# Transformer trunk with gMLP, retention and windowed-attention mixers, feed-forward and gating

A Trainium2 kernel in raw Bass, and a series of changes to it. Each change is traced through the code, then its result is given.

`plan_schedule` builds one list of events, and the tensor, scalar, vector and GpSimd programs each walk that list in the same order, while the SP program issues the loads and stores. Weights arrive in pieces through three `raw` buffers; the scalar engine rounds each piece into `w_hi`, the vector engine subtracts to get `w_lo`, and `mm3` sums three products of the high and low parts in PSUM. A "T" event transposes a row tile of the activations into two `banks`, and `split_T` divides the result into `h_hi` and `h_lo`. The engines are ordered by hand-placed semaphores, whose awaited counts are mostly computed from an event's position in the schedule or from the layer, tile and piece indices.

## The inputs

The reference program's inputs, by name, type and shape:

~~~text
x: float32 [1, 512, 1024]
p: float32 [2, 1, 512, 256]
norm_mix_pre: float32 [2, 1024]
w_in: float32 [2, 1024, 2688]
gmlp_ln_w: float32 [2, 256]
gmlp_ln_b: float32 [2, 256]
gmlp_ws: float32 [2, 4, 128, 128]
gmlp_bs: float32 [2, 4, 128]
ret_gn_w: float32 [2, 384]
attn_sinks: float32 [2, 6]
w_out: float32 [2, 1024, 1024]
norm_mix_post: float32 [2, 1024]
norm_ffn_pre: float32 [2, 1024]
w_ffn_in: float32 [2, 1024, 5632]
w_ffn_out: float32 [2, 2816, 1024]
norm_ffn_post: float32 [2, 1024]
w_ple_gate: float32 [2, 1024, 1024]
w_ple_proj: float32 [2, 256, 1024]
ple_norm: float32 [2, 1024]
~~~

## The kernel

This version passes the check below. Parts that the changes do not touch are left out, as marked.

~~~python
import numpy as np
import concourse.bass as bass
from concourse import mybir
F32 = mybir.dt.float32
F32R = mybir.dt.float32r
BF16 = mybir.dt.bfloat16
I32 = mybir.dt.int32
ALU = mybir.AluOpType
ACT = mybir.ActivationFunctionType
AX = mybir.AxisListType
P = 128
D = 1024
S = 512
TILES = S // P
KD = D // P
HD = 64
A_HEADS = 4
B_HEADS = 6
C_HEADS = 6
BW = B_HEADS * HD
AW = A_HEADS * HD
FF = 2816
FCH = FF // P
PLE = 256
EPS = 1e-6
NEG = -1e30
SLOTS = 3
RAWS = 3
PIECE = 1024
GROUPS = {
# ... lines 31 to 38 left out
GNAMES = list(GROUPS)
def plan_strips():
    strips = []
    for g, (_, width) in GROUPS.items():
        n = 1 if width == 256 else 2
        strips += [("in", g, i) for i in range(n)]
    strips += [("out", None, i) for i in (3, 2, 1, 0)]
    strips += [("ffn", None, j) for j in range(FCH)]
    strips += [("fo", None, i) for i in range(FCH // 2)]
    strips += [("ple", None, 0)]
    strips += [("gate", None, i) for i in range(4)]
    return strips
STRIPS = plan_strips()
NS = len(STRIPS)
SIDX = {s: i for i, s in enumerate(STRIPS)}
def plan_mixers():
    at = {}
    def put(u, *e):
        at.setdefault(u, []).append(e)
# ... lines 58 to 71 left out
def plan_schedule(depth):
# ... lines 73 to 77 left out
    def add(*e, lay=None):
        ev.append((layer if lay is None else lay, e))
    def mm(strip, m, lay=None):
        add("mm", strip, m, lay=lay)
    def close(strip):
        add("conv", SIDX[strip] + SLOTS)
    def tail(pair, renew, after):
        lay = layer + (after == "mix")
        for m in range(TILES):
            mm(pair[0], m)
            if m >= 1:
                add(*renew, m - 1)
            if m >= 2 and after != "mix":
                add("T", after, m - 2, lay=lay)
            if m >= 1 and after == "ffn":
                add("pre", after, m - 1, lay=lay)
            if m == TILES - 1:
                close(pair[0])
            mm(pair[1], m)
            if m >= 1 and after == "mix" and lay < depth:
                add("T", after, m - 1, lay=lay)
                if m < TILES - 1:
                    add("pre", after, m - 1, lay=lay)
    add("T", "mix", 0)
    add("conv", 0)
    add("pre", "mix", 0)
    for layer in range(depth):
        if layer == 0:
            mm(ins[0], 0)
            add("T", "mix", 1)
            add("conv", 1)
            add("pre", "mix", 1)
            mm(ins[0], 1)
            add("T", "mix", 2)
            add("T", "mix", 3)
            add("conv", 2)
            add("pre", "mix", 2)
            mm(ins[0], 2)
            add("pre", "mix", 3)
            mm(ins[1], 0)
            mm(ins[1], 1)
            mm(ins[0], 3)
            close(ins[0])
        at = plan_mixers()
        u = 4
        for s in ins[1:]:
            for m in range(TILES):
                if u >= 6:
                    mm(s, m)
# ... lines 127 to 151 left out
        add("T", "ffn", 2)
        add("pre", "ffn", 3)
        mm(f[1], 0)
        add("T", "ffn", 3)
# ... lines 156 to 188 left out
        if nxt < depth:
# ... lines 190 to 193 left out
            add("T", "mix", 3, lay=nxt)
            add("pre", "mix", 2, lay=nxt)
            add("pre", "mix", 3, lay=nxt)
            mm(ins[0], 2, nxt)
            mm(ins[1], 0, nxt)
            mm(ins[1], 1, nxt)
            mm(ins[0], 3, nxt)
            add("conv", SIDX[ins[0]] + SLOTS, lay=nxt)
        else:
            add("gated", 3)
    return ev
ACT_EVAC = ["ckv", "cq", "bv", "a", "bg"]
DVE_EVAC = ["bk", "bq"]
POSTS = ["mix", "ffn", "ple"]
TSTAGES = ["mix", "ffn", "gate"]
def small_tables():
    f = np.float32
    pos = np.arange(S, dtype=f)
    def angles(half, theta):
        inv = (1.0 / (f(theta) ** (np.arange(half, dtype=f) / f(half)))).astype(f)
        a = (pos[:, None] * inv[None, :]).astype(f).reshape(TILES, P, half).transpose(1, 0, 2)
        return np.cos(a).astype(f).reshape(P, -1), np.sin(a).astype(f).reshape(P, -1)
    rc, rs = angles(HD // 2, 10000.0)
    sc, ss = angles(HD // 8, 500000.0)
    i = np.arange(P)
    lower_t = (i[:, None] <= i[None, :]).astype(f)
    later = (i[None, :] > i[:, None]).astype(np.int32)
    g = np.log(1.0 - 2.0 ** (-5.0 - np.arange(B_HEADS, dtype=np.float64)))
    ages = np.arange(S).reshape(TILES, P).T[:, :, None] + 1.0
    qs = np.exp(ages * g).reshape(P, TILES * B_HEADS)
    ks = (np.exp(-ages * g) * HD ** -0.5).reshape(P, TILES * B_HEADS)
    table = np.concatenate([np.eye(P), rc, rs, sc, ss, lower_t, qs, ks], 1)
    return np.ascontiguousarray(table.astype(f)), later
TABLE_COLS = {}
_at = 0
for _n, _w in (("ident", P), ("rcos", 128), ("rsin", 128), ("scos", 32), ("ssin", 32), ("lowT", P),
               ("qs", TILES * B_HEADS), ("ks", TILES * B_HEADS)):
    TABLE_COLS[_n] = (_at, _at + _w)
    _at += _w
TABLE_W = _at
def build_trunk(nc, depth, x_in, p_t, pre_mix, w_in, ln_w, ln_b, ws_t, bs_t, gn_w, sinks, w_out,
                post_mix, pre_ffn, w_ffn_in, w_ffn_out, post_ffn, w_gate, w_ple, ple_norm,
                table, later, out):
    KB = 1024
    BASE = (nc.sbuf_base + 31) // 32 * 32
    def place(name, shape, dt, kb):
        return nc.alloc_sbuf_tensor_at(name, shape, dt, offset=BASE + int(kb * KB))
# ... lines 241 to 244 left out
    mid_lo = place("mid_lo", [P, FCH, S], F32R, 92)
    raw = [place(f"raw{i}", [P, PIECE], F32, 136 + 4 * i) for i in range(RAWS)]
    w_hi = [place(f"w_hi{i}", [P, 2 * PIECE], F32R, 148 + 8 * i) for i in range(SLOTS)]
    w_lo = [place(f"w_lo{i}", [P, 2 * PIECE], F32R, 172 + 8 * i) for i in range(SLOTS)]
# ... lines 249 to 296 left out
    def T_(name):
        a, b = TABLE_COLS[name]
        return tab[:, a:b]
    tiny_at = [0]
    def small(n):
        a = tiny_at[0]
        tiny_at[0] += n
        return tiny[:, a:a + n]
# ... lines 305 to 329 left out
    banks = [nc.alloc_psum_tensor(f"bank{i}", [P, 512], F32) for i in range(8)]
    sems = {}
    def sem(name):
        sems[name] = nc.alloc_semaphore(name)
        return sems[name]
    x_loaded = [sem(f"x_loaded{m}") for m in range(TILES)]
    raw_loaded = [sem(f"raw_loaded{i}") for i in range(RAWS)]
    table_loaded = sem("table_loaded")
    ident_loaded = sem("ident_loaded")
    consts_loaded = sem("consts_loaded")
    params_loaded = sem("params_loaded")
    ws_loaded = sem("ws_loaded")
    post_w_loaded = sem("post_w_loaded")
    pre_w_loaded = sem("pre_w_loaded")
    mix_col_loaded = sem("mix_col_loaded")
    ple_w_loaded = sem("ple_w_loaded")
    p_loaded = sem("p_loaded")
    stored = sem("stored")
    first_raw = [sem(f"first_raw{i}") for i in range(2)]
    first_hi = sem("first_hi")
    first_lo = sem("first_lo")
    hi_ready = sem("hi_ready")
    lo_ready = sem("lo_ready")
    mm_done = sem("mm_done")
    x_T = sem("x_T")
    h_hi_ready = sem("h_hi_ready")
    h_lo_ready = sem("h_lo_ready")
    post_sq = sem("post_sq")
    post_r = sem("post_r")
    x_new = sem("x_new")
    ple_ready = sem("ple_ready")
    pre_sq = sem("pre_sq")
    pre_r = sem("pre_r")
    xn_ready = sem("xn_ready")
    evac_act = sem("evac_act")
    evac_dve = sem("evac_dve")
# ... lines 366 to 419 left out
    schedule = plan_schedule(depth)
    order_mm = {(layer, *e[1:]): i for i, (layer, e) in enumerate(
        [entry for entry in schedule if entry[1][0] == "mm"])}
    last_use = {layer * NS + SIDX[strip]: i for (layer, strip, _), i in order_mm.items()}
# ... lines 424 to 427 left out
    def y_count(layer, e):
        return len(order_yT) - order_yT[::-1].index((layer, e))
    order_T = [(layer, *e[1:]) for layer, e in schedule if e[0] == "T"]
    def t_count(layer, stage, m, half=1):
        return 2 * order_T.index((layer, stage, m)) + half + 1
    order_post = [(layer, *e[1:]) for layer, e in schedule if e[0] == "post"]
    def post_count(layer, stage, m):
        return order_post.index((layer, stage, m)) + 1
    def post_used(n):
        layer, stage, m = order_post[n - 1]
        if stage == "ple":
            return ple_ready, layer * TILES + m + 1
        return x_new, x_count(layer, stage, m)
    def x_count(layer, stage, m):
        return layer * 3 * TILES + TSTAGES.index(stage) * TILES + m + 1
    def pre_count(layer, stage, m):
        return layer * 2 * TILES + (TILES if stage == "ffn" else 0) + m + 1
    def xn_count(layer, m):
        return layer * TILES + m + 1
    def mm_count(layer, strip, m):
        return order_mm[(layer, strip, m)] + 1
    def used_count(g):
        return last_use[g] + 1
    def group_final(gname):
        n = 1 if GROUPS[gname][1] == 256 else 2
        return ("in", gname, n - 1)
    def evac(layer, gname, m):
        if gname in ACT_EVAC:
            return evac_act, layer * 4 * len(ACT_EVAC) + 4 * ACT_EVAC.index(gname) + m + 1
        return evac_dve, layer * 4 * len(DVE_EVAC) + 4 * DVE_EVAC.index(gname) + m + 1
    def pieces(g):
        layer, (kind, name, i) = g // NS, STRIPS[g % NS]
        def view(w, k0, kn, c0, cn):
            return w[layer, k0 * P:(k0 + kn) * P, c0:c0 + cn].rearrange("(k p) c -> p k c", p=P)
        if kind == "in":
            c0, width = GROUPS[name]
            kn = KD // (1 if width == 256 else 2)
            return [view(w_in, i * kn + j * kn // 2, kn // 2, c0, width) for j in range(2)]
        if kind == "ffn":
            return [view(w_ffn_in, 0, KD, j * FF + i * P, P) for j in range(2)]
        w = {"out": w_out, "fo": w_ffn_out, "gate": w_gate, "ple": w_ple}[kind]
        return [view(w, 2 * i + j, 1, 0, D) for j in range(2)]
    def piece_size(g):
        kind, name, _ = STRIPS[g % NS]
        return GROUPS[name][1] * (4 if GROUPS[name][1] == 256 else 2) if kind == "in" else PIECE
    QUARTERS = [slice(q * D // 4, (q + 1) * D // 4) for q in range(4)]
    def ends(layer, m):
        return layer == depth - 1 and m == TILES - 1
    def in_parts(g, j):
        kind, name, i = STRIPS[g % NS]
        n = piece_size(g)
        if kind == "out" and 2 <= 2 * i + j < 5:
            return [(slice(0, n), gn_col[:, 2 * i + j - 2:2 * i + j - 1])]
        if kind != "in":
            return [(slice(0, n), None)]
        width = GROUPS[name][1]
        kn = n // width
        k0 = (i * 2 + j) * kn
        return [(slice(k * width, (k + 1) * width), mix_col[:, k0 + k:k0 + k + 1]) for k in range(kn)]
    def swa_bank(c, g):
        return banks[4 + 2 * (c % 2) + g]
    def ret_y_bank(c):
        return banks[7] if c < TILES - 1 else banks[5]
    with nc.Block() as block:
        @block.sync
        def _(sp):
            def load_x(m):
                sp.dma_start(x[:, m, :], x_in[m * P:(m + 1) * P, :]).then_inc(x_loaded[m], 16)
            sp.dma_start(tab[:, 0:P], table[:, 0:P]).then_inc(ident_loaded, 16)
            load_x(0)
            sp.dma_start(mix_col[:], pre_mix[0]).then_inc(mix_col_loaded, 16)
            for g in range(depth * NS):
# ... lines 500 to 514 left out
                if s == SIDX[("ffn", None, 6)]:
                    sp.wait_ge(x_new, x_count(layer, "mix", 3))
                    sp.dma_start(post_w[:], post_ffn[layer:layer + 1, :].partition_broadcast(P)).then_inc(post_w_loaded, 16)
                if s == SIDX[("ple", None, 0)]:
                    sp.wait_ge(mm_done, used_count(layer * NS + SIDX[("fo", None, 5)]))
                    sp.dma_start(ple_w[:], ple_norm[layer:layer + 1, :].partition_broadcast(P)).then_inc(ple_w_loaded, 16)
                    if layer + 1 < depth:
                        sp.dma_start(mix_col[:], pre_mix[layer + 1]).then_inc(mix_col_loaded, 16)
                    sp.dma_start(p_raw[:], p_t[layer].rearrange("(k p) t -> p k t", p=P)).then_inc(p_loaded, 16)
                n = piece_size(g)
                for j, view in enumerate(pieces(g)):
                    q = 2 * g + j
                    if q >= RAWS:
                        sp.wait_ge(lo_ready, q - RAWS + 1)
                    dst = raw[q % RAWS][:, 0:n].rearrange("p (k c) -> p k c", k=view.shape[1])
                    if q < 2:
                        sp.dma_start(dst[:, 0:2, :], view[:, 0:2, :]).then_inc(first_raw[q], 16)
                        sp.dma_start(dst[:, 2:4, :], view[:, 2:4, :]).then_inc(raw_loaded[q], 16)
                    else:
                        sp.dma_start(dst, view).then_inc(raw_loaded[q % RAWS], 16)
                    if q == 1:
                        load_x(1)
                    if q == 2:
                        load_x(2)
                        sp.dma_start(tab[:, P:TABLE_W], table[:, P:TABLE_W]).then_inc(table_loaded, 16)
                        load_x(3)
                        sp.dma_start(later_m[:], later).then_inc(consts_loaded, 16)
            for m in range(TILES - 1):
                sp.wait_ge(x_new, x_count(depth - 1, "gate", m))
                sp.dma_start(out[m * P:(m + 1) * P, :], x[:, m, :]).then_inc(stored, 16)
            for q, cols in enumerate(QUARTERS):
                sp.wait_ge(last_x, q + 1)
                sp.dma_start(out[S - P:S, cols], x[:, TILES - 1, cols]).then_inc(stored, 16)
            sp.wait_ge(stored, 16 * (TILES - 1 + len(QUARTERS)))
        @block.tensor
        def _(pe):
            def mm3(out_ap, a_hi, a_lo, b_hi, b_lo, start, stop):
                pe.matmul(out_ap, a_hi, b_hi, start=start, stop=False, skip_group_check=True)
                pe.matmul(out_ap, a_hi, b_lo, start=False, stop=False, skip_group_check=True)
                return pe.matmul(out_ap, a_lo, b_hi, start=False, stop=stop, skip_group_check=True)
            def ts(m):
                return slice(m * P, (m + 1) * P)
            def mm_in(layer, g, strip, m):
                _, name, i = strip
                width = GROUPS[name][1]
                n = 1 if width == 256 else 2
                kn = KD // n
                if i == 0:
                    gi = GNAMES.index(name)
                    if gi:
                        pe.wait_ge(*evac(layer, GNAMES[gi - 1], m))
                    else:
                        pe.wait_ge(h_lo_ready, t_count(layer, "mix", m))
                hi = w_hi[g % SLOTS][:, 0:kn * width].rearrange("p (k c) -> p k c", k=kn)
                lo = w_lo[g % SLOTS][:, 0:kn * width].rearrange("p (k c) -> p k c", k=kn)
                for k in range(kn):
                    if g == 0 and k % 4 < 3:
                        pe.wait_ge(first_lo, k - k // 4 + 1)
                    elif g == 0:
                        pe.wait_ge(lo_ready, k // 4 + 1)
                    elif k % (kn // 2) == 0:
                        pe.wait_ge(lo_ready, 2 * g + 1 + k // (kn // 2))
                    kk = i * kn + k
                    last = mm3(banks[m][:, 0:width], h_hi[:, kk, ts(m)], h_lo[:, kk, ts(m)],
                               hi[:, k, :], lo[:, k, :], kk == 0, kk == KD - 1)
                return last
            def mm_rows(a_hi, a_lo, k0, g, m, first, final):
                for k in range(2):
                    for half in range(2):
                        c = slice(k * D + half * 512, k * D + half * 512 + 512)
                        last = mm3(banks[2 * m + half][:, :], a_hi[:, k0 + k, ts(m)], a_lo[:, k0 + k, ts(m)],
                                   w_hi[g % SLOTS][:, c], w_lo[g % SLOTS][:, c],
                                   first and k == 0, final and k == 1)
                return last
            def mm_end(g):
                for half in range(2):
                    for k in range(2):
                        c = slice(k * D + half * 512, k * D + half * 512 + 512)
                        last = mm3(banks[2 * (TILES - 1) + half][:, :], h_hi[:, KD - 2 + k, ts(TILES - 1)],
                                   h_lo[:, KD - 2 + k, ts(TILES - 1)], w_hi[g % SLOTS][:, c], w_lo[g % SLOTS][:, c],
                                   False, k == 1)
                    if half == 0:
                        last.then_inc(last_half, 1)
                return last
            def mm_ffn(layer, g, strip, m):
                j = strip[2]
                cols = slice(0, S) if m is None else slice(m * S // 2, (m + 1) * S // 2)
                for part in range(2):
                    for k in range(KD):
                        c = slice(part * PIECE + k * P, part * PIECE + (k + 1) * P)
                        last = mm3(banks[2 * (j % 4) + part][:, cols], w_hi[g % SLOTS][:, c],
                                   w_lo[g % SLOTS][:, c], h_hi[:, k, cols], h_lo[:, k, cols],
                                   k == 0, k == KD - 1)
                return last
            def block_of(layer, strip, m):
                g = layer * NS + SIDX[strip]
                kind, _, i = strip
                if kind != "in":
                    pe.wait_ge(lo_ready, 2 * (g + 1))
                if kind == "in":
                    last = mm_in(layer, g, strip, m)
# ... lines 616 to 645 left out
                else:
                    if i == 0:
                        pe.wait_ge(ple_ready, layer * TILES + m + 1)
                    if i == 3 and ends(layer, m):
                        last = mm_end(g)
                    else:
                        last = mm_rows(h_hi, h_lo, 2 * i, g, m, i == 0, i == 3)
                last.then_inc(mm_done, 1)
            def transposes(layer, stage, m):
                src = x[:, m, :]
                if stage == "gate":
                    pe.wait_ge(x_new, x_count(layer, "ffn", m))
                elif stage == "mix" and layer == 0:
                    pe.wait_ge(x_loaded[m], 16)
                elif stage == "mix":
# ... lines 661 to 671 left out
            def rows(g):
                return slice(HD * g, HD * (g + 1))
            pe.wait_ge(ident_loaded, 16)
            for layer, e in schedule:
# ... lines 676 to 738 left out
                elif kind == "ret_T":
# ... lines 740 to 744 left out
                    else:
                        pe.wait_ge(y_lo_ready, y_count(layer, ("swa_yT", 2)))
                    for i, src in enumerate((bk, bq)):
                        for j in range(3):
                            last = pe.transpose(banks[4 + i][:, j * P:(j + 1) * P],
# ... lines 750 to 760 left out
                elif kind == "ret_o":
# ... lines 762 to 766 left out
                    for j in range(3):
# ... lines 768 to 770 left out
                        for g in range(2):
                            cols = slice(j * P + g * HD, j * P + (g + 1) * HD)
                            last = pe.matmul(banks[4][:, cols], scm[:, g, j, :], bv[:, c, cols],
                                             start=(c == 0), stop=True, skip_group_check=True)
                    last.then_inc(ret_o, 1)
# ... lines 776 to 792 left out
                elif kind == "gmlp_mix":
# ... lines 794 to 796 left out
                    for hh in range(A_HEADS):
                        col = (hh % 2) * TILES * HD
                        last = pe.matmul(banks[6 + hh // 2][:, col:col + TILES * HD], wsT[:, hh, :],
                                         vn[:, :, hh * HD:(hh + 1) * HD], start=True, stop=True,
                                         skip_group_check=True)
# ... lines 802 to 808 left out
                        last.then_inc(y_T, 1)
        @block.scalar
        def _(act):
            def y_split(layer, e, bank, dst):
                n = y_count(layer, e)
                act.wait_ge(y_T, n)
                act.activation(dst, bank, ACT.Copy).then_inc(y_hi_ready, 1)
            def conv(g):
                if g >= depth * NS:
                    return
                n = piece_size(g)
                if g >= SLOTS:
                    act.wait_ge(mm_done, used_count(g - SLOTS))
                for j in range(2):
                    q = 2 * g + j
                    if q < 2:
                        act.wait_ge(first_raw[q], 16)
                    else:
                        act.wait_ge(raw_loaded[q % RAWS], 16 * (q // RAWS + 1))
                    if j == 0 and g % NS == 0:
                        act.wait_ge(mix_col_loaded, 16 * (g // NS + 1))
                    if j == 0 and STRIPS[g % NS] == ("out", None, 2):
                        act.wait_ge(params_loaded, 16 * 5 * (g // NS + 1))
                    for i, (cols, col) in enumerate(in_parts(g, j)):
                        if q < 2 and i:
                            last.then_inc(first_hi, 1)
                        if q < 2 and i == 2:
                            act.wait_ge(raw_loaded[q], 16)
                        last = act.activation(w_hi[g % SLOTS][:, j * n + cols.start:j * n + cols.stop],
                                              raw[q % RAWS][:, cols], ACT.Copy,
                                              scale=1.0 if col is None else col)
                    last.then_inc(hi_ready, 1)
            squares = [0, 0]
            def after_squares():
                if squares[0]:
                    act.wait_ge(pre_sq, squares[0])
                if squares[1]:
                    act.wait_ge(post_sq, squares[1])
            def pre(layer, stage, m):
                n = pre_count(layer, stage, m)
                if layer == 0 and stage == "mix":
                    act.wait_ge(x_loaded[m], 16)
                elif stage == "mix":
# ... lines 852 to 860 left out
            def split_T(layer, stage, m):
                for half in range(2):
                    dst = h_hi[:, 4 * half:4 * half + 4, m * P:(m + 1) * P]
                    act.wait_ge(x_T, t_count(layer, stage, m, half))
                    src = banks[2 * m + half][:, :].rearrange("p (k t) -> p k t", k=4)
                    act.activation(dst, src, ACT.Copy).then_inc(h_hi_ready, 1)
            for layer, e in schedule:
                kind = e[0]
                if kind == "conv":
                    conv(layer * NS + e[1])
                elif kind == "T":
                    split_T(layer, e[1], e[2])
                elif kind == "post":
# ... lines 874 to 884 left out
                    act.activation(junk[:, 512:D], banks[2 * m + 1][:, :], ACT.Square, scale=D ** -0.5,
                                   accum_out=ss_post[n % 2][:, 1:2]).then_inc(post_sq, 1)
                    if stage == "ffn" and m == 0:
                        act.wait_ge(p_loaded, 16 * (layer + 1))
                        act.activation(p_hi[:], p_raw[:], ACT.Copy).then_inc(p_hi_ready, 1)
                elif kind == "pre":
                    pre(layer, e[1], e[2])
                elif kind == "gated":
                    m = e[1]
# ... lines 894 to 897 left out
                    if ends(layer, m):
                        for q, cols in enumerate(QUARTERS):
                            if q == 0:
                                act.wait_ge(last_half, 1)
                            if q == 2:
                                act.wait_ge(mm_done, mm_count(layer, ("gate", None, 3), m))
                            act.activation(sig[:, cols], banks[2 * m + q // 2][:, (q % 2) * 256:(q % 2 + 1) * 256],
                                           ACT.Sigmoid).then_inc(last_sig, 1)
                        continue
# ... lines 907 to 1005 left out
        def _(pool):
            steps = [0]
            def step(ins):
                steps[0] += 1
                ins.then_inc(pool_step, 1)
                pool.wait_ge(pool_step, steps[0])
# ... lines 1012 to 1014 left out
            pool.wait_ge(pool_init, 3)
            def pre(layer, stage, m):
                n = pre_count(layer, stage, m)
                pool.wait_ge(pre_sq, n)
                if stage == "ffn" and xn_count(layer, m) > 2:
                    pool.wait_ge(xn_ready, xn_count(layer, m) - 2)
                if n > 1:
# ... lines 1022 to 1026 left out
                if stage == "mix":
                    h = slice(m * B_HEADS, (m + 1) * B_HEADS)
                    pool.wait_ge(pre_r, n)
                    if n == 1:
                        pool.wait_ge(table_loaded, 16)
                    pool.tensor_scalar(s_v[m], T_("ks")[:, h], r_mix[m], r_mix[m], ALU.mult, ALU.mult)
                    step(pool.tensor_scalar(s_o[m], T_("qs")[:, h], r_mix[m], None, ALU.mult))
            for layer, e in schedule:
                kind = e[0]
                if kind == "post":
# ... lines 1037 to 1044 left out
                    pool.tensor_tensor(r_post[n % 2], t_post, half_neg[:, 0:1], ALU.pow).then_inc(post_r, 1)
                elif kind == "pre":
                    pre(layer, e[1], e[2])
                elif kind == "swa_cur" and e[1] == 0:
                    if layer:
                        pool.wait_ge(x_new, x_count(layer - 1, "ffn", 3))
                    pool.memset(state[:], 0.0).then_inc(state_zero, 1)
                    pool.wait_ge(ws_loaded, 16 * (layer + 1))
                    pool.affine_select(out=wsT[:], in_=wsT[:], compare_op=ALU.is_ge, fill=0.0, base=0,
                                       pattern=[[0, A_HEADS], [1, P]],
                                       channel_multiplier=-1).then_inc(ws_ready, 1)
                elif kind == "mm" and e[1] == group_final("bv"):
                    m = e[2]
                    pool.wait_ge(v_summed, layer * TILES + m + 1)
# ... lines 1059 to 1103 left out
        def _(dve):
            counts = {}
            def done(ins, signal):
                counts[signal.name] = counts.get(signal.name, 0) + 1
                ins.then_inc(signal, 1)
                return signal, counts[signal.name]
            def landed(token):
                if token:
                    dve.wait_ge(*token)
            def step(ins):
                landed(done(ins, dve_step))
            def heads(ap, n):
                return ap.rearrange("p (h d) -> p h d", h=n)
            def conv(g):
                if g >= depth * NS:
                    return
                n = piece_size(g)
                for j in range(2):
                    q = 2 * g + j
                    if q >= 2:
                        dve.wait_ge(hi_ready, q + 1)
                    lo = w_lo[g % SLOTS][:, j * n:(j + 1) * n]
                    hi = w_hi[g % SLOTS][:, j * n:(j + 1) * n].bitcast(F32)
                    for i, (cols, col) in enumerate(in_parts(g, j)):
                        if q < 2 and i:
                            done(last, first_lo)
                        if q < 2 and i < 3:
                            dve.wait_ge(first_hi, 3 * j + i + 1)
                        elif q < 2:
                            dve.wait_ge(hi_ready, q + 1)
                        if col is None:
                            last = dve.tensor_tensor(lo, raw[q % RAWS][:, cols], hi, ALU.subtract)
                        else:
                            last = dve.scalar_tensor_tensor(out=lo[:, cols], in0=raw[q % RAWS][:, cols],
                                                            scalar=col, in1=hi[:, cols],
                                                            op0=ALU.mult, op1=ALU.subtract)
                    done(last, lo_ready)
            def pre(layer, m):
                n = pre_count(layer, "ffn", m)
                dve.wait_ge(pre_r, n)
                if xn_count(layer, m) > 2:
                    lay, r = divmod(xn_count(layer, m) - 3, TILES)
                    dve.wait_ge(x_T, t_count(lay, "ffn", r))
                dve.wait_ge(pre_w_loaded, 16 * (layer + 1))
                done(dve.scalar_tensor_tensor(out=xn[(xn_count(layer, m) - 1) % 2][:], in0=x[:, m, :],
                                              scalar=r_pre[n % 2], in1=pre_w[:], op0=ALU.mult, op1=ALU.mult), xn_ready)
            def rope_full(layer, which, m):
                dst = (bk, bq)[which]
                xr = banks[m][:, 0:BW].rearrange("p (h s d) -> p h s d", h=6, s=2)
                ar = rope_a[:].rearrange("p (h s d) -> p h s d", h=6, s=2)
# ... lines 1154 to 1157 left out
                dve.tensor_tensor(ar, xr, cos, ALU.mult)
                landed(done(dve.tensor_tensor(br, xr, sin, ALU.mult), evac_dve))
                o = dst[:, m, :].rearrange("p (h s d) -> p h s d", h=6, s=2)
                dve.tensor_tensor(o[:, :, 0, :], ar[:, :, 0, :], br[:, :, 1, :], ALU.subtract)
                spent["rope"] = done(dve.tensor_tensor(o[:, :, 1, :], ar[:, :, 1, :], br[:, :, 0, :], ALU.add), b_roped)
            def rope_part(buf, n, m, signal):
                xr = heads(buf, n)[:, :, 0:16].rearrange("p h (s d) -> p h s d", s=2)
                ar = rope_a[:, 0:16 * n].rearrange("p (h s d) -> p h s d", h=n, s=2)
                br = rope_b[:, 0:16 * n].rearrange("p (h s d) -> p h s d", h=n, s=2)
                landed(spent.get("rope"))
                cos = T_("scos")[:, m * 8:(m + 1) * 8][:, None, None, :].to_broadcast([P, n, 2, 8])
                sin = T_("ssin")[:, m * 8:(m + 1) * 8][:, None, None, :].to_broadcast([P, n, 2, 8])
                dve.tensor_tensor(ar, xr, cos, ALU.mult)
                step(dve.tensor_tensor(br, xr, sin, ALU.mult))
                dve.tensor_tensor(xr[:, :, 0, :], ar[:, :, 0, :], br[:, :, 1, :], ALU.subtract)
                spent["rope"] = done(dve.tensor_tensor(xr[:, :, 1, :], ar[:, :, 1, :], br[:, :, 0, :], ALU.add), signal)
            def y_split(layer, e, bank, hi, lo):
                dve.wait_ge(y_hi_ready, y_count(layer, e))
                done(dve.tensor_tensor(lo, bank, hi.bitcast(F32), ALU.subtract), y_lo_ready)
            def mask3(ap):
                return ap[:, None, :].to_broadcast([P, 3, P])
            dve.wait_ge(pool_init, 3)
            spent = {}
            def split_T(layer, stage, m):
                for half in range(2):
                    src = banks[2 * m + half][:, :].rearrange("p (k t) -> p k t", k=4)
                    hi = h_hi[:, 4 * half:4 * half + 4, m * P:(m + 1) * P]
                    lo = h_lo[:, 4 * half:4 * half + 4, m * P:(m + 1) * P]
                    dve.wait_ge(h_hi_ready, t_count(layer, stage, m, half))
                    done(dve.tensor_tensor(lo, src, hi.bitcast(F32), ALU.subtract), h_lo_ready)
            for layer, e in schedule:
                kind = e[0]
                if kind == "conv":
                    conv(layer * NS + e[1])
                elif kind == "T":
                    split_T(layer, e[1], e[2])
                elif kind == "post":
# ... lines 1195 to 1204 left out
                    for half in range(2):
                        c = slice(half * 512, half * 512 + 512)
                        dst = ple_n[:, m, c] if stage == "ple" else upd[:, c]
                        last = dve.scalar_tensor_tensor(out=dst, in0=banks[2 * m + half][:, :],
                                                        scalar=r_post[n % 2], in1=wrow[:, c],
                                                        op0=ALU.mult, op1=ALU.mult)
                    if stage == "ple":
                        done(last, ple_ready)
                    else:
                        step(last)
                        spent["upd"] = done(dve.tensor_tensor(x[:, m, :], x[:, m, :], upd[:], ALU.add), x_new)
                    if stage == "ffn" and m == 0:
                        dve.wait_ge(p_hi_ready, layer + 1)
                        done(dve.tensor_tensor(p_lo[:], p_raw[:], p_hi[:].bitcast(F32),
                                          ALU.subtract), p_lo_ready)
                elif kind == "pre":
                    if e[1] == "ffn":
                        pre(layer, e[2])
                elif kind == "gated":
                    m = e[1]
                    if ends(layer, m):
                        for q, cols in enumerate(QUARTERS):
                            dve.wait_ge(last_sig, q + 1)
                            step(dve.tensor_tensor(sig[:, cols], sig[:, cols], ple_n[:, m, cols], ALU.mult))
                            done(dve.tensor_tensor(x[:, m, cols], x[:, m, cols], sig[:, cols], ALU.add), last_x)
                        continue
                    dve.wait_ge(sig_ready, layer * TILES + m + 1)
                    dve.wait_ge(ple_ready, layer * TILES + m + 1)
                    step(dve.tensor_tensor(sig[:], sig[:], ple_n[:, m, :], ALU.mult))
                    done(dve.tensor_tensor(x[:, m, :], x[:, m, :], sig[:], ALU.add), x_new)
                elif kind == "mid":
                    j = e[1]
                    b = 2 * (j % 4) + 1
                    dve.wait_ge(silu_ready, layer * FCH + j + 1)
                    done(dve.tensor_tensor(banks[b][:, :], silu_g[:], banks[b][:, :], ALU.mult), prod_ready)
                    dve.wait_ge(mid_hi_ready, layer * FCH + j + 1)
                    done(dve.tensor_tensor(mid_lo[:, j, :], banks[b][:, :], mid_hi[:, j, :].bitcast(F32),
# ... lines 1242 to 1362 left out
_ORDER = ["x_in", "p_t", "pre_mix", "w_in", "ln_w", "ln_b", "ws_t", "bs_t", "gn_w", "sinks", "w_out",
          "post_mix", "pre_ffn", "w_ffn_in", "w_ffn_out", "post_ffn", "w_gate", "w_ple", "ple_norm",
          "table", "later"]
def kernel(x, p, norm_mix_pre, w_in, gmlp_ln_w, gmlp_ln_b, gmlp_ws, gmlp_bs, ret_gn_w, attn_sinks,
# ... lines 1367 to 1386 left out
    for name in _ORDER:
        a = np.ascontiguousarray(values[name])
        arrays[f"in_{name}"] = a
        args.append(nc.dram_tensor(f"in_{name}", a.shape, mybir.dt.from_np(a.dtype), kind="ExternalInput").ap())
    out = nc.dram_tensor("out", [S, D], F32, kind="ExternalOutput").ap()
# ... lines 1392 to 1395 left out
~~~

## The check

Each version is built for the chip and then run in the instruction-level simulator with its race detector on. The run must end, and the outputs must be finite and agree with the reference within bounds. A version can fail by a data race (a PSUM bank conflict among them), a semaphore race, a deadlock, NaN or inf, wrong values, a read of memory that it has not written, or a refusal by the build. The simulator fills memory that was never written with NaN and refuses most reads of bytes that still belong to an earlier tile.

## Change 1, to the kernel above

~~~diff
--- before.py
+++ after.py
@@ -98,17 +98,15 @@
                 add("T", after, m - 1, lay=lay)
                 if m < TILES - 1:
                     add("pre", after, m - 1, lay=lay)
-    add("T", "mix", 0)
-    add("conv", 0)
-    add("pre", "mix", 0)
+    for m, stage in ((0, "T"), (0, "conv"), (1, "T"), (0, "pre")):
+        add("conv", 0) if stage == "conv" else add(stage, "mix", m)
     for layer in range(depth):
         if layer == 0:
             mm(ins[0], 0)
-            add("T", "mix", 1)
+            add("T", "mix", 2)
             add("conv", 1)
             add("pre", "mix", 1)
             mm(ins[0], 1)
-            add("T", "mix", 2)
             add("T", "mix", 3)
             add("conv", 2)
             add("pre", "mix", 2)
@@ -217,12 +215,13 @@
     sc, ss = angles(HD // 8, 500000.0)
     i = np.arange(P)
     lower_t = (i[:, None] <= i[None, :]).astype(f)
+    upper_t = (i[:, None] > i[None, :]).astype(f)
     later = (i[None, :] > i[:, None]).astype(np.int32)
     g = np.log(1.0 - 2.0 ** (-5.0 - np.arange(B_HEADS, dtype=np.float64)))
     ages = np.arange(S).reshape(TILES, P).T[:, :, None] + 1.0
     qs = np.exp(ages * g).reshape(P, TILES * B_HEADS)
     ks = (np.exp(-ages * g) * HD ** -0.5).reshape(P, TILES * B_HEADS)
-    table = np.concatenate([np.eye(P), rc, rs, sc, ss, lower_t, qs, ks], 1)
+    table = np.concatenate([np.eye(P), rc, rs, sc, ss, lower_t, upper_t, qs, ks], 1)
     return np.ascontiguousarray(table.astype(f)), later
 TABLE_COLS = {}
 _at = 0
@@ -345,9 +344,6 @@
     ple_w_loaded = sem("ple_w_loaded")
     p_loaded = sem("p_loaded")
     stored = sem("stored")
-    first_raw = [sem(f"first_raw{i}") for i in range(2)]
-    first_hi = sem("first_hi")
-    first_lo = sem("first_lo")
     hi_ready = sem("hi_ready")
     lo_ready = sem("lo_ready")
     mm_done = sem("mm_done")
@@ -527,11 +523,7 @@
                     if q >= RAWS:
                         sp.wait_ge(lo_ready, q - RAWS + 1)
                     dst = raw[q % RAWS][:, 0:n].rearrange("p (k c) -> p k c", k=view.shape[1])
-                    if q < 2:
-                        sp.dma_start(dst[:, 0:2, :], view[:, 0:2, :]).then_inc(first_raw[q], 16)
-                        sp.dma_start(dst[:, 2:4, :], view[:, 2:4, :]).then_inc(raw_loaded[q], 16)
-                    else:
-                        sp.dma_start(dst, view).then_inc(raw_loaded[q % RAWS], 16)
+                    sp.dma_start(dst, view).then_inc(raw_loaded[q % RAWS], 16)
                     if q == 1:
                         load_x(1)
                     if q == 2:
@@ -568,11 +560,7 @@
                 hi = w_hi[g % SLOTS][:, 0:kn * width].rearrange("p (k c) -> p k c", k=kn)
                 lo = w_lo[g % SLOTS][:, 0:kn * width].rearrange("p (k c) -> p k c", k=kn)
                 for k in range(kn):
-                    if g == 0 and k % 4 < 3:
-                        pe.wait_ge(first_lo, k - k // 4 + 1)
-                    elif g == 0:
-                        pe.wait_ge(lo_ready, k // 4 + 1)
-                    elif k % (kn // 2) == 0:
+                    if k % (kn // 2) == 0:
                         pe.wait_ge(lo_ready, 2 * g + 1 + k // (kn // 2))
                     kk = i * kn + k
                     last = mm3(banks[m][:, 0:width], h_hi[:, kk, ts(m)], h_lo[:, kk, ts(m)],
@@ -821,19 +809,12 @@
                     act.wait_ge(mm_done, used_count(g - SLOTS))
                 for j in range(2):
                     q = 2 * g + j
-                    if q < 2:
-                        act.wait_ge(first_raw[q], 16)
-                    else:
-                        act.wait_ge(raw_loaded[q % RAWS], 16 * (q // RAWS + 1))
+                    act.wait_ge(raw_loaded[q % RAWS], 16 * (q // RAWS + 1))
                     if j == 0 and g % NS == 0:
                         act.wait_ge(mix_col_loaded, 16 * (g // NS + 1))
                     if j == 0 and STRIPS[g % NS] == ("out", None, 2):
                         act.wait_ge(params_loaded, 16 * 5 * (g // NS + 1))
-                    for i, (cols, col) in enumerate(in_parts(g, j)):
-                        if q < 2 and i:
-                            last.then_inc(first_hi, 1)
-                        if q < 2 and i == 2:
-                            act.wait_ge(raw_loaded[q], 16)
+                    for cols, col in in_parts(g, j):
                         last = act.activation(w_hi[g % SLOTS][:, j * n + cols.start:j * n + cols.stop],
                                               raw[q % RAWS][:, cols], ACT.Copy,
                                               scale=1.0 if col is None else col)
@@ -1120,17 +1101,10 @@
                 n = piece_size(g)
                 for j in range(2):
                     q = 2 * g + j
-                    if q >= 2:
-                        dve.wait_ge(hi_ready, q + 1)
+                    dve.wait_ge(hi_ready, q + 1)
                     lo = w_lo[g % SLOTS][:, j * n:(j + 1) * n]
                     hi = w_hi[g % SLOTS][:, j * n:(j + 1) * n].bitcast(F32)
-                    for i, (cols, col) in enumerate(in_parts(g, j)):
-                        if q < 2 and i:
-                            done(last, first_lo)
-                        if q < 2 and i < 3:
-                            dve.wait_ge(first_hi, 3 * j + i + 1)
-                        elif q < 2:
-                            dve.wait_ge(hi_ready, q + 1)
+                    for cols, col in in_parts(g, j):
                         if col is None:
                             last = dve.tensor_tensor(lo, raw[q % RAWS][:, cols], hi, ALU.subtract)
                         else:
~~~

The change moves the layer-0 "mix" transposes of row tiles 1 and 2 one step earlier, loads and converts the first weight pieces whole without `first_raw`, `first_hi` and `first_lo`, and adds `upper_t` to the concatenated table. Two things are to be checked: whether every remaining wait on `raw_loaded`, `hi_ready` and `lo_ready` covers the whole first pieces, and whether the `TABLE_COLS` offsets match the column order that `small_tables` concatenates.

SP now loads each piece with one DMA that adds 16 to `raw_loaded[q % RAWS]`. Pieces 0 and 1 are the first users of `raw_loaded[0]` and `raw_loaded[1]`, and the scalar `conv` awaits 16 * (q // RAWS + 1) = 16 before its first part. One `hi_ready` increment hangs on the last part of a piece, and the vector `conv` awaits q + 1 before adding one to `lo_ready`. `mm_in` awaits 1 and 2 at the first block of each half. These counts cover both whole pieces.

`TABLE_COLS` still lists eight names: `lowT` at 448-576, `qs` at 576-600, `ks` at 600-624, so `TABLE_W` is 624. The concatenated array now has `upper_t` at 576-704, `qs` at 704-728 and `ks` at 728-752. SP loads `table[:, P:TABLE_W]`, so the true `qs` and `ks` never reach `tab`.

`T_("qs")` and `T_("ks")` therefore return zeros and ones of `upper_t`. For tile 0, head 0, partition 0, `qs` should be 0.96875 and `ks` 0.129; both read 0. GpSimd multiplies these into `s_o[m]` and `s_v[m]`, so the retention scales are wrong in every layer.

Verdict: it gives wrong values.

Result: the version gave wrong values.

~~~text
output 0 (1, 512, 1024): relative error 5.600e-01 (under 2e-2 is asked for); farthest at (0, 266, 962): 6.01118803024292 for -2.4877543449401855
~~~

## Change 2, to the kernel above

~~~diff
--- before.py
+++ after.py
@@ -829,11 +829,7 @@
                         act.wait_ge(mix_col_loaded, 16 * (g // NS + 1))
                     if j == 0 and STRIPS[g % NS] == ("out", None, 2):
                         act.wait_ge(params_loaded, 16 * 5 * (g // NS + 1))
-                    for i, (cols, col) in enumerate(in_parts(g, j)):
-                        if q < 2 and i:
-                            last.then_inc(first_hi, 1)
-                        if q < 2 and i == 2:
-                            act.wait_ge(raw_loaded[q], 16)
+                    for cols, col in in_parts(g, j):
                         last = act.activation(w_hi[g % SLOTS][:, j * n + cols.start:j * n + cols.stop],
                                               raw[q % RAWS][:, cols], ACT.Copy,
                                               scale=1.0 if col is None else col)
@@ -1120,17 +1116,10 @@
                 n = piece_size(g)
                 for j in range(2):
                     q = 2 * g + j
-                    if q >= 2:
-                        dve.wait_ge(hi_ready, q + 1)
+                    dve.wait_ge(hi_ready, q + 1)
                     lo = w_lo[g % SLOTS][:, j * n:(j + 1) * n]
                     hi = w_hi[g % SLOTS][:, j * n:(j + 1) * n].bitcast(F32)
-                    for i, (cols, col) in enumerate(in_parts(g, j)):
-                        if q < 2 and i:
-                            done(last, first_lo)
-                        if q < 2 and i < 3:
-                            dve.wait_ge(first_hi, 3 * j + i + 1)
-                        elif q < 2:
-                            dve.wait_ge(hi_ready, q + 1)
+                    for cols, col in in_parts(g, j):
                         if col is None:
                             last = dve.tensor_tensor(lo, raw[q % RAWS][:, cols], hi, ALU.subtract)
                         else:
~~~

The change drops the per-part signals and waits on `first_hi` and `first_lo`, and the mid-piece wait on `raw_loaded[q]`, from the scalar and vector `conv` functions. Two things are to be checked: whether the scalar engine reads the second half of `raw[0]` and `raw[1]` only after its DMA has landed, and whether every wait on `first_lo` in `mm_in` has increments that satisfy it.

SP still splits pieces 0 and 1. `dst[:, 0:2, :]` adds 16 to `first_raw[q]`, and `dst[:, 2:4, :]` adds 16 to `raw_loaded[q]`. The scalar `conv` for q < 2 awaits `first_raw[q]` at 16 and, for piece 0, `mix_col_loaded`; the only wait on `raw_loaded[q]` for these pieces was the deleted one at i == 2.

Its loop now runs through all four 256-column parts. Parts 0 and 1 read columns 0-511, which `first_raw[0]` covers. Part 2 reads `raw[0]` from column 512, which the second DMA writes, and no wait stands between them. Both DMAs leave from SP, but `first_raw[0]` is raised only by the first of them, which is issued earlier, so 16 on `first_raw[0]` says nothing about the second half. This read races with the DMA.

`mm_in` holds a second fault: at g == 0, k = 0 it awaits `first_lo` at 1, and the diff deleted the only increment, `done(last, first_lo)`. The tensor engine would park there for ever. The race is met first, because scalar `conv(0)` itself waits only on loads and stands behind T 0 alone, which precedes that matmul.

Verdict: it fails with a data race.

Result: the version failed with a data race.

~~~text
RaceCondition: Single-core race (core 0)
READ(raw0_54) without proper synchronization with prior op WRITE(raw0_54) that updates raw_loaded0 to 16, but this READ only waited on raw_loaded0 >= 0. The prior op is SDMA packets on HWDGE queue of SP (qSPDynamicHW) engines 0,1,2,3,4,5,6,7,8,9,10,11,12,13,14,15 (#4 on engine 0).
Prior Instruction I-122 :  SP DMACopy out=[dt.float32@raw0_54_set+512:[[1024, 128], [256, 2], [1, 256]]] in=[dt.float32@in_w_in_set+690560:[[2688, 128], [344064, 2], [1, 256]]] queue=qSPDynamicHW mode=Copy oob_is_err=True cce_op=AluOpType.bypass single_packet=False ant_dge_precooked=True  update:S[raw_loaded0]+=16
[cut]
~~~

## Change 3, to the kernel above

~~~diff
--- before.py
+++ after.py
@@ -98,17 +98,15 @@
                 add("T", after, m - 1, lay=lay)
                 if m < TILES - 1:
                     add("pre", after, m - 1, lay=lay)
-    add("T", "mix", 0)
-    add("conv", 0)
-    add("pre", "mix", 0)
+    for m, stage in ((0, "T"), (0, "conv"), (1, "T"), (0, "pre")):
+        add("conv", 0) if stage == "conv" else add(stage, "mix", m)
     for layer in range(depth):
         if layer == 0:
             mm(ins[0], 0)
-            add("T", "mix", 1)
+            add("T", "mix", 2)
             add("conv", 1)
             add("pre", "mix", 1)
             mm(ins[0], 1)
-            add("T", "mix", 2)
             add("T", "mix", 3)
             add("conv", 2)
             add("pre", "mix", 2)
~~~

The change reorders the start of the schedule so that the layer-0 "mix" transposes of row tiles 1 and 2 each come one step earlier. Two things are to be checked: whether the `banks` written by each earlier transpose hold nothing still needed by a matmul or split, and whether the new order leaves every wait on `x_loaded`, `x_T`, `h_hi_ready` and `h_lo_ready` reachable by all engines.

`split_T` takes row tile m from `banks[2 * m + half]`, and `mm_in` writes `banks[m][:, 0:width]`. T 1 now fills banks 2 and 3 ahead of mm 0, which writes bank 0, and T 2 fills banks 4 and 5 ahead of mm 1, which writes bank 1. Nothing earlier in the schedule has put data in the two banks that each of them fills. Later writers wait: mm 1, 2 and 3 await `h_lo_ready` at 4, 6 and 8, while the splits release banks 1, 2 and 3 at counts 2, 3 and 4. Nothing needed is lost.

`order_T` still lists tiles 0, 1, 2, 3, so `t_count` stays 2m + half + 1 for `x_T`, `h_hi_ready` and `h_lo_ready`. In layer 0 these transposes await `x_loaded[m]`. SP issues `load_x(1)` after piece 1, and `load_x(2)` and `load_x(3)` after piece 2; its `lo_ready` wait begins at q = 3, behind all three loads.

The tensor, scalar and vector engines walk one list. T 1 and T 2 need no result of a pre, and conv 0, which waits on loads and, on the vector engine, on its own scalar part, still stands before mm 0. Each such wait points at a load, at an earlier entry or, in the order tensor, scalar, vector, at the same entry, so all can be reached.

Verdict: it passes the check.

Result: the version passed the check.
